# A change to a kernel

A Trainium2 kernel in raw Bass. Each change is traced through the code before it is run; then its result is given, and at the end why.

## The inputs

From the reference program:

~~~python
D_MODEL = 1024
BATCH = 1
SEQ = 512
DEPTH = 2
GRID_W = 64
CTX_LEN = 256
D_MIX = D_MODEL
HEAD_DIM = 64
POOL_GROUPS = 4
POOL_WINDOWS = (2, 4, 8, 16)
POOL_DIM = D_MIX // 4
POOL_GROUP_DIM = POOL_DIM // POOL_GROUPS
NA_HEADS = (D_MIX - POOL_DIM) // 2 // HEAD_DIM
NA_DIM = NA_HEADS * HEAD_DIM
NA_KH = 8
NA_KW = 16
RET_HEADS = (D_MIX - POOL_DIM - NA_DIM) // HEAD_DIM
RET_DIM = RET_HEADS * HEAD_DIM
RET_CHUNK = 128
D_FF = 2816
CONV_W = 3
ROPE_BASE = 10000.0
ROT_QUARTER = HEAD_DIM // 4
EPS = 1e-6
NEG_INF = -1e30
IN_SIZES = (POOL_DIM, NA_DIM, NA_DIM, NA_DIM, RET_DIM, RET_DIM, RET_DIM, RET_DIM)
IN_DIM = sum(IN_SIZES)
SPLIT_POINTS = tuple(int(s) for s in np.cumsum(IN_SIZES)[:-1])
DEPTH_2 = 1
MEM_TOKENS = 256
MLA_HEADS = 8
MLA_NOPE = 64
MLA_ROPE = 32
MLA_V = 64
MLA_Q_RANK = 256
MLA_KV_RANK = 128
Q_BLOCK = 128
HY_WIDTH = D_MODEL - MLA_HEADS * MLA_V
HY_ORDER = 2
HY_DIRS = 2
HY_BANDS = 16
HY_EMB = 1 + 2 * HY_BANDS
HY_FFN = 64
HY_TARGET = 1e-2
OFF_Q = 0
def setup_inputs(seed=0):
    out = dict(first_inputs(seed))
    for name, value in second_inputs(seed + 1).items():
        if name != "x":
            out[name + "_2"] = value
    return out
def setup_inputs(seed=0):
    import zlib
    import numpy as np
    out = dict(_drawn_inputs(seed))
    spreads = {}
    factors = {'norm1_g': 3.088,
     'na_rpb': 8.0,
     'ret_gn_g': 7.065,
     'norm2_g': 2.959,
     'conv_b': 2.903,
     'q_norm_g_2': 3.444,
     'hy_freq_2': 5.769,
     'attn_out_g_2': 3.779,
     'hy_out_g_2': 3.539,
     'cross_norm_g_2': 8.0,
     'mem_norm_g_2': 8.0,
     'ffn_norm_g_2': 2.827,
     'b_route_group_2': 23.953,
     'b_route_expert_2': 14.23,
     'final_norm_g_2': 7.795}
    for name, (base, spread) in spreads.items():
        noise = np.random.default_rng([zlib.crc32(name.encode()), seed]).standard_normal(out[name].shape)
        drawn = base * np.exp(spread * noise) if base else spread * noise
        out[name] = __import__('jax').numpy.asarray(drawn.astype(out[name].dtype))
    for name, factor in factors.items():
        out[name] = (out[name] * factor).astype(out[name].dtype)
    return out
~~~

## The kernel

This version passes the check below. Parts that the changes do not touch are left out, as marked.

~~~python
import contextlib
import dataclasses
import math
import numpy as np
import concourse.bass as bass
from concourse import mybir
from concourse.alu_op_type import AluOpType as ALU
F32 = mybir.dt.float32
F32R = mybir.dt.float32r
ACT = mybir.ActivationFunctionType
AX = mybir.AxisListType.X
P = 128
D = 1024
KT = D // P
S = 512
# ... lines 16 to 26 left out
STRIP = 2048
RING = 3
MLA_HEADS = 8
# ... lines 30 to 43 left out
MQ, MKV, MKR, HY = 0, 2, 3, 4
# ... lines 45 to 75 left out
PLAN = strip_plan()
STRIPS = len(PLAN)
WIDTH = [len(rows) // P * len(cols) for _, rows, cols in PLAN]
# ... lines 79 to 84 left out
        self.at, self.n = {}, 0
    def add(self, name, count):
        self.at[name] = self.n
# ... lines 88 to 156 left out
    swap = np.zeros((P, P), f)
    for q in range(64, 96):
        first = q < 80
# ... lines 160 to 166 left out
    weight = np.where(low == 0, 1.0, 2.0) / NFFT
    cos, sin = np.cos(angle(n, low)) * weight, np.sin(angle(n, low)) * weight
# ... lines 169 to 218 left out
    for i, ((name, l), rows, cols) in enumerate(PLAN):
# ... lines 220 to 241 left out
        self.sem = nc.alloc_semaphore(name)
        self.base = self.n = 0
    def up(self, by=1):
        self.n += by
        return self.sem
    def at(self, k):
        return self.base + k
    def now(self):
        return self.base + self.n
# ... lines 251 to 253 left out
def settle(engine, instruction, signal):
    instruction.then_inc(signal.up(), 1)
    engine.wait_ge(signal.sem, signal.now())
class Unit:
    def __init__(self, need, weight, tiles, partitions, width, rows=None, first=0, onto=False, carry=False):
        self.need, self.weight, self.tiles, self.rows, self.onto, self.carry = need, weight, tiles, rows, onto, carry
        self.partitions, self.width, self.first = partitions, width, first
        self.pieces = [(a, b) for a, b in ((first, min(first + width, 512)), (512, first + width)) if a < b]
class Deferred:
    def __init__(self, b, l, which, need_ctx, squares, rstd, rooms):
        self.b, self.l, self.which = b, l, which
        self.first = 0 if need_ctx else CTX
# ... lines 266 to 289 left out
        dst = self.squares[0] if k == 0 else self.squares[1 + (k - 1) % 3]
# ... lines 291 to 331 left out
        self.done, self.ready, self.sined = b.sig("features_done"), b.sig("reduced"), b.sig("sined")
# ... lines 333 to 382 left out
        for which, root in ((1, self.rstd), (0, self.first_rstd)):
# ... lines 384 to 407 left out
        settle(dve, dve.scalar_tensor_tensor(out=self.rstd, in0=self.areas[1], scalar=1.0 / D, in1=self.rstd, op0=ALU.mult, op1=ALU.add), varied)
# ... lines 409 to 446 left out
        return act.activation(self.b.rounded(self.rooms[k][1]), value, ACT.Identity, scale=gain)
# ... lines 448 to 472 left out
def tiles_in(width, *areas):
    return [a[:, i * width:(i + 1) * width] for a in areas for i in range(a.shape[1] // width)]
# ... lines 475 to 480 left out
    def __init__(self, b, first, count, bank, partial, resident=None):
        self.b, self.first, self.count, self.partial, self.resident = b, first, count, partial, resident
        self.partial_ps = [b.bank(0, 256), b.bank(1, 256)] if resident else [bank[:, 0:256]]
        self.sums_ps = b.bank(2, 256) if resident else bank[:, 256:512]
        self.copied, self.summed = b.sig("partial_copied"), b.sig("partial_summed")
        self.ends = []
# ... lines 487 to 521 left out
        ps = self.sums_ps[:, 0:4 * self.count].rearrange("p (m s) -> p m s", s=2)
# ... lines 523 to 533 left out
class Builder:
    def __init__(self, nc, t, out):
# ... lines 536 to 538 left out
        def alloc(name, cols, twin=False):
            at = (nc.sbuf_base + 31) // 32 * 32
            area = nc.alloc_sbuf_tensor(name, [P, cols], F32)[:, :]
# ... lines 542 to 548 left out
        self.ring = alloc("ring", (RING + 2) * STRIP, twin=True)
# ... lines 550 to 555 left out
        self.work = alloc("work", 10872, twin=True)
        self.ps = nc.alloc_psum_tensor("ps", [P, 4096], F32)[:, :]
# ... lines 558 to 570 left out
        self.ahead = self.turn = 0
        self.freed_at = []
        self.ramp, self.ramp_landed = self.work[:, 9728:10370], nc.alloc_semaphore("ramp_landed")
        self.hyena_landed = nc.alloc_semaphore("hyena_landed")
        self.swap_landed = nc.alloc_semaphore("swapped_tiles_landed")
        self.landed = [nc.alloc_semaphore(f"strip_landed_{i}") for i in range(RING)]
        self.done = self.sig("product_done")
    def sig(self, name):
        if name not in self.signals:
            self.signals[name] = Signal(self.nc, name)
        return self.signals[name]
    @contextlib.contextmanager
    def stage(self):
        with self.nc.Block(no_gpsimd_drain=True) as block:
            yield block
        for s in self.signals.values():
            s.close()
# ... lines 588 to 590 left out
    def bank(self, b, width=512, rows=P, first=0):
        return self.ps[first:first + rows, b * 512:b * 512 + width]
    def load_strips(self, sp, most=RING):
        until = min(len(self.freed_at) + most, STRIPS)
        for i in range(self.issued, until):
            if i >= RING:
                sp.wait_ge(self.done.sem, self.freed_at[i - RING])
            slot = i % RING
            sp.dma_start(self.ring[:, slot * STRIP:slot * STRIP + WIDTH[i]],
                         self.t["stream"][i, :, 0:WIDTH[i]]).then_inc(self.landed[slot], 16)
        self.issued = until
# ... lines 602 to 605 left out
    def rounded(self, area):
        return self.twins[area.tensor.name][:, area.offset:area.offset + area.shape[1]]
    def split_high(self, act, value, high):
        return act.activation(self.rounded(high), value, ACT.Copy)
    def high_of(self, n):
        return self.high[(n + self.turn) % 2][:, 0:WIDTH[n]]
# ... lines 612 to 616 left out
        self.ahead = count
# ... lines 618 to 633 left out
    def split_low(self, dve, value, high):
        return dve.tensor_tensor(self.rounded(value), value, self.rounded(high).bitcast(F32), ALU.subtract)
    def strips_freed(self, count):
        self.freed_at += [self.done.now()] * count
    def load(self, items):
        landed = self.sig("inputs_landed")
        with self.stage() as block:
            @block.scalar
            def _(act):
                for dst, src in items:
                    act.dma_start(dst, src).then_inc(landed.up(16), 16)
                act.wait_ge(landed.sem, landed.now())
        done, taken = self.done, self.sig("taken_by_vector")
    def project(self, units, strips, finish, sources, banks_each=1, prefetch=None, deferred=None, add=None, gpsimd=None,
                early=None, following_strip=False, loads=None, following_halves=False, after=None, beside=None, tiles_ahead=0):
        first = len(self.freed_at)
        done, taken = self.done, self.sig("taken_by_vector")
# ... lines 651 to 653 left out
        ahead, self.ahead = self.ahead, 0
        last_unit = {s: i for i, u in enumerate(units) for s in u.need}
        ends, evicted = [], []
# ... lines 657 to 660 left out
        def place(i):
            a = (i % slots) * banks_each * 512 + units[i].first
            return self.ps[0:units[i].partitions, a:a + units[i].width]
# ... lines 664 to 720 left out
            def _(sp):
                if loads:
                    loads(sp)
                self.load_strips(sp)
                if prefetch:
                    prefetch(sp)
# ... lines 727 to 775 left out
        self.ahead = int(following_strip)
    def attention(self, heads, nq, width, depth, q, k, v, outs, scale, tmp, modulation=None, prefetch=None, ahead=0, normed_pairs=None, paired=None,
# ... lines 778 to 780 left out
        exped, normed, turned = self.sig("exponentials"), self.sig("normalised"), self.sig("turned")
        copied, valued, stored = self.sig("turned_copied"), self.sig("valued"), self.sig("stored")
# ... lines 783 to 785 left out
        at = 4 * width
# ... lines 787 to 789 left out
        units = heads * nq
# ... lines 791 to 797 left out
        next_high = self.sig("next_high")
# ... lines 799 to 801 left out
        with self.stage() as block:
            @block.tensor
            def _(pe):
# ... lines 805 to 824 left out
                def values(h):
# ... lines 826 to 830 left out
                    for n in range(n_out):
# ... lines 832 to 834 left out
                        dst = outs(h)[n]
                        r0, rows = dst.base_partition(), dst.shape[0]
# ... lines 837 to 865 left out
            def _(sp):
                if prefetch:
                    prefetch(sp)
                self.load_strips(sp)
            @block.vector
            def _(dve):
# ... lines 872 to 882 left out
                def store(h):
# ... lines 884 to 888 left out
                    for n in range(n_out):
                        m = h * n_out + n
                        dve.wait_ge(valued.sem, valued.at(m + 1))
                        dst = outs(h)[n]
                        r0, rows = dst.base_partition(), dst.shape[0]
# ... lines 894 to 953 left out
    def start(self):
        landed, done = self.sig("inputs_landed"), self.sig("conditioned")
# ... lines 956 to 959 left out
            def _(sp):
                for i, (area, strip_landed) in enumerate(self.first_modulation):
                    sp.dma_start(area, self.t["first_modulation"][i]).then_inc(strip_landed, 16)
                self.load_strips(sp, 1)
                sp.dma_start(self.h, self.t["tokens"]).then_inc(self.sig("tokens_landed").up(16), 16)
                self.load_strips(sp)
            @block.scalar
            def _(act):
                for dst, src in ((self.vec, self.t["vectors"]), (self.base, self.t["base"])):
                    act.dma_start(dst, src).then_inc(landed.up(16), 16)
                act.wait_ge(landed.sem, landed.now())
                act.wait_ge(zeroed.sem, zeroed.at(1))
                act.activation(self.cond_kept, self.v("c", 0, 16).rearrange("p (k s) -> p k s", s=2), ACT.Silu)
                act.activation(self.cond[:, :, 0:2], self.v("c", 0, 16).rearrange("p (k s) -> p k s", s=2), ACT.Silu).then_inc(done.up(), 1)
                act.wait_ge(done.sem, done.now())
            @block.vector
            def _(dve):
                dve.memset(self.cond, 0.0).then_inc(zeroed.up(), 1)
    def modulation(self):
        work = ModulationProducts(self, 0, MOD_FIRST, self.bank(0), tiles_in(256, self.work[:, 0:512]), self.first_modulation)
# ... lines 980 to 982 left out
            def _(pe):
                for n in range(MOD_FIRST):
                    work.products(pe, n)
                work.sum(pe, MOD_FIRST - 1)
            @block.scalar
            def _(act):
                for n in range(MOD_FIRST):
                    work.copy(act, n)
                self.high_ahead(act, views)
                act.wait_ge(self.sig("tokens_landed").sem, 16)
            @block.vector
            def _(dve):
                self.low_ahead(dve, views)
                work.finish(dve)
    def input_projection(self, l, need_ctx):
# ... lines 998 to 1003 left out
        units = [Unit([m // 2], halves(m), range(KT), P, T + 2 if whole[m] else S + 2, first=0 if whole[m] else CTX) for m in range(NPX)]
        bias = self.small[:, 0:2 * NPX].rearrange("p (m s) -> p m s", s=2)
        def finish(dve, m, ps):
# ... lines 1007 to 1017 left out
        self.project(units, 12, finish, banks_each=2, sources=rooms, deferred=deferred, add=add)
    def pooling(self, l, need_ctx):
# ... lines 1020 to 1023 left out
        self.rope_table, table_landed = self.high[1][:, 0:1024], self.sig("table_landed")
        values = self.xn[:, 0:15 * 384].rearrange("p (n c) -> p n c", n=15)
        self.va, self.vr = values[:, 0:9, :], values[:, 9:15, :]
        turned, copied = self.sig("turned"), self.sig("turned_copied")
# ... lines 1028 to 1033 left out
        landed = self.sig("inputs_landed")
        step, ready = [self.sig("pool_step"), self.sig("vector_step")], [self.sig("pooled_0"), self.sig("pooled_1")]
        done = self.sig("product_done")
        def windows(eng, n):
# ... lines 1038 to 1042 left out
            for level in range(2 + 2 * n):
                dst = buf[n][(level + 1) % 4]
# ... lines 1045 to 1054 left out
            for a, b, o in runs:
                eng.tensor_tensor(buf[n][4][:, a:b], buf[n][4][:, a:b], px[:, n, a:b], ALU.subtract).then_inc(ready[n].up(), 1)
        with self.stage() as block:
            @block.sync
            def _(sp):
                sp.dma_start(inv, self.t["pool"].rearrange("p (n t) -> p n t", n=2)).then_inc(landed.up(16), 16)
                sp.dma_start(self.rope_table, self.t["rope"]).then_inc(table_landed.up(16), 16)
                sp.wait_ge(table_landed.sem, table_landed.now())
                sp.wait_ge(turned.sem, turned.at(15))
                for b in range(8):
                    to, of = slice(16 * b, 16 * b + 16), slice(16 * (b ^ 1), 16 * (b ^ 1) + 16)
                    sp.dma_start(px[to, NAV:NAV + 6, 0:S], px[of, RQ:RQ + 6, 0:S]).then_inc(self.swap_landed, 16)
            @block.scalar
            def _(act):
                for i in range(3):
                    act.activation(px[:, GATE + i, 0:gate_width], px[:, GATE + i, 0:gate_width], ACT.Silu)
                for n in range(15):
                    act.wait_ge(turned.sem, turned.at(n + 1))
                    act.activation(values[:, n, :], self.bank(4 + n % 4, 384), ACT.Copy).then_inc(copied.up(), 1)
            @block.gpsimd
            def _(pool):
                pool.wait_ge(landed.sem, landed.at(16))
                windows(pool, 0)
            @block.vector
            def _(dve):
                dve.tensor_tensor(centring, self.ident, self.group, ALU.subtract).then_inc(centred.up(), 1)
                dve.wait_ge(landed.sem, landed.at(16))
                windows(dve, 1)
                for n in range(2):
                    dve.wait_ge(done.sem, done.at(n + 1))
                    for a, b, o in runs:
                        dve.tensor_scalar(px[:, n, a:b], self.ps[:, n * 1024 + a:n * 1024 + b], self.v(("pool_scale", l), n), None, ALU.mult)
            @block.tensor
            def _(pe):
                for n, (tile, a) in enumerate(value_tiles):
                    if n >= 4:
                        pe.wait_ge(copied.sem, copied.at(n - 3))
# ... lines 1092 to 1097 left out
                            mm = pe.matmul(self.bank(4 + n % 4)[:, p * P:(p + 1) * P], px[:, tile + p, a:a + P], centring, start=True, stop=True)
                    mm.then_inc(turned.up(), 1)
                for n in range(2):
                    pe.wait_ge(ready[n].sem, ready[n].at(len(runs)))
                    for half in range(2):
                        r = slice(64 * half, 64 * half + 64)
                        for a, b, o in runs:
# ... lines 1105 to 1133 stand in the diff
        first, end = (MOD_FIRST, MOD_CONTEXT) if l == 0 else (MOD_SECOND, MOD_STRIPS)
        modulation = ModulationProducts(self, first, end - first, self.bank(7), tiles_in(256, w[:, 9216:9728]))
        conditioned = self.sig("conditioned")
        scored, tk = self.sig("scored"), self.sig("max_taken")
        exped, inverted, normed = self.sig("exponentials"), self.sig("sums_inverted"), self.sig("normalised")
        turned, copied, valued, stored = self.sig("turned"), self.sig("turned_copied"), self.sig("valued"), self.sig("stored")
        vstep, zeroed = self.sig("vector_step"), self.sig("zeroed")
        units, ahead = 12, 4
        bias_in = [self.sig(f"bias_landed_{i}") for i in range(ahead)]
        pbuf = [a.rearrange("p (e k) -> p e k", e=2) for a in tiles_in(1024, w[:, 0:3072], self.high[0][:, 0:1024])]
        cos, sin = self.rope_table[:, 0:S], self.rope_table[:, S:2 * S]
        rotated = self.sig("rotated")
        pt = w[:, 3072:5120].rearrange("p (u e t q) -> p u e t q", u=2, e=2, t=4)
        gt = w[:, 5120:9216].rearrange("p (u e k) -> p u e k", u=ahead, e=2)
        stat = self.small[:, 0:24].rearrange("p (u a e) -> p u a e", u=4, a=3)
        half = [slice(0, 64), slice(64, 128)]
# ... lines 1150 to 1152 left out
        local = [[va[:, first], va[:, first + 2]] for first in WINDOW]
        share = [range(u * modulation.count // units, (u + 1) * modulation.count // units) if modulation else () for u in range(units)]
        with self.stage() as block:
            @block.tensor
            def _(pe):
                def scores(u):
# ... lines 1159 to 1162 left out
                    for out, first in ((slice(0, 256), a), (slice(256, 512), S)):
# ... lines 1164 to 1167 left out
                def turn(u):
                    for e in range(2):
                        pe.wait_ge(normed.sem, normed.at(2 * u + e + 1))
                        if u >= 1:
                            pe.wait_ge(copied.sem, copied.at(2 * u + e - 1))
                        for t in range(4):
                            mm = pe.transpose(tps[e][:, t * P:(t + 1) * P], pbuf[u % 4][:, e, t * P:(t + 1) * P], self.ident)
                        mm.then_inc(turned.up(), 1)
                def values(u):
                    p, i = divmod(u, 4)
                    pe.wait_ge(copied.sem, copied.at(2 * u + 2))
# ... lines 1179 to 1204 left out
            def _(sp):
                if l == DEPTH - 1:
                    self.load_ramp(sp)
                self.load_strips(sp)
            @block.gpsimd
            def _(pool):
                pool.memset(gt[:, :, :, 256:512], 0.0).then_inc(zeroed.up(), 1)
                for u in range(units):
                    pool.wait_ge(inverted.sem, inverted.at(u + 1))
                    for e in range(2):
                        pool.tensor_scalar(pbuf[u % 4][:, e, :], pbuf[u % 4][:, e, :], stat[:, u % 4, 2, e:e + 1], None, ALU.mult).then_inc(normed.up(), 1)
            @block.vector
            def _(dve):
                def top(u):
                    dve.wait_ge(scored.sem, scored.at(u + 1))
                    dve.wait_ge(bias_in[u % ahead].sem, bias_in[u % ahead].at(16 * (u // ahead + 1)))
# ... lines 1221 to 1293 left out
    def context_attention(self):
        px, va = self.px, self.va
        def rows(h):
# ... lines 1297 to 1308 left out
    def retention(self, l, need_ctx):
        px, vr = self.px, self.vr
        w = self.work
        at = [0]
# ... lines 1313 to 1318 left out
        table = self.ramp
# ... lines 1320 to 1323 left out
        at[0] = 1560
# ... lines 1325 to 1333 left out
        landed, vstep = self.sig("inputs_landed"), self.sig("vector_step")
        powered, masked, scored = self.sig("powered"), self.sig("masked"), self.sig("scored")
        turned, decayed, updated = self.sig("turned"), self.sig("keys_decayed"), self.sig("state_updates")
# ... lines 1337 to 1559 left out
    def output_projection(self, src, segments, residual, prefetch=None, add=None, gpsimd=None, next_sources=None, tiles_ahead=0, rooms=None):
        width = segments[-1][1]
        units = [Unit([m // 2], halves(m), range(KT), P, width) for m in range(KT)]
        next_high, after = self.sig("next_high"), None
# ... lines 1564 to 1570 left out
        def finish(eng, i, ps):
            for a, b, gate in segments:
                if gate is None:
                    ins = eng.tensor_tensor(residual(i)[:, a:b], ps[:, a:b], residual(i)[:, a:b], ALU.add)
                else:
                    ins = eng.scalar_tensor_tensor(out=residual(i)[:, a:b], in0=ps[:, a:b], scalar=gate(i), in1=residual(i)[:, a:b],
                                                   op0=ALU.mult, op1=ALU.add)
            return ins
        self.project(units, 4, finish, banks_each=2, prefetch=prefetch, add=add, gpsimd=gpsimd, after=after,
                     following_strip=bool(next_sources), following_halves=bool(next_sources), tiles_ahead=tiles_ahead,
                     sources=[(src(k)[:, 0:width], room) for k, room in zip(range(KT), rooms or tiles_in(width, self.work))])
# ... lines 1582 to 1595 left out
        ahead, self.ahead = self.ahead, 0
# ... lines 1597 to 1603 left out
        done, evicted, shifted, convolved = self.sig("product_done"), self.sig("scaled"), self.sig("shifted"), self.sig("convolved")
# ... lines 1605 to 1607 left out
        low_x, high_x = ([self.rounded(s[part]) for s in deferred.rooms] for part in (0, 1))
        tiled = lambda a: a.rearrange("p (k c) -> p k c", k=KT)
        high_w = [tiled(self.rounded(self.high[0][:, c * 1024:(c + 1) * 1024])) for c in range(2)]
        first = len(self.freed_at)
# ... lines 1612 to 1620 left out
        next_high = self.sig("next_high")
# ... lines 1622 to 1627 left out
            def _(pool):
                pool.memset(w[:, 0:4 * 772], 0.0).then_inc(zeroed.up(), 1)
# ... lines 1630 to 1651 left out
            def _(sp):
                self.load_strips(sp)
# ... lines 1654 to 1743 left out
    def ffn_down(self, l, need_ctx):
        width = T if need_ctx else S
        g, segments = self.g, self.gates(l, 5, need_ctx)
        units = [Unit([2 * m, 2 * m + 1], lambda w, j: w[j // 11].rearrange("p (k c) -> p k c", k=FT // 2)[:, j % 11, :], range(FT), P, width)
                 for m in range(KT)]
        def finish(eng, i, ps):
            for a, b, gate in segments:
                ins = eng.scalar_tensor_tensor(out=self.h[:, i, a:b], in0=ps[:, a:b], scalar=gate(i), in1=self.h[:, i, a:b],
                                               op0=ALU.mult, op1=ALU.add)
            return ins
        last = l == DEPTH - 1
        sources, tiles_ahead = self.down_sources(l, width)
# ... lines 1756 to 1779 left out
        settle(eng, eng.scalar_tensor_tensor(out=arg, in0=k, scalar=-two_pi_hi, in1=arg, op0=ALU.mult, op1=ALU.add), vstep)
        settle(eng, eng.scalar_tensor_tensor(out=arg, in0=k, scalar=-two_pi_lo, in1=arg, op0=ALU.mult, op1=ALU.add), vstep)
# ... lines 1782 to 1785 left out
        for dst, src in ((w[:, 10240:10240 + S + 5], self.t["hyena"]), (w[0:65, 6144:8192], self.t["filter"]), (w[:, 8192:10240], self.t["decay"]),
                         (w[:, 0:6144], self.t["dft"])):
            sp.dma_start(dst, src).then_inc(self.hyena_landed, 16)
    def hyena_filters(self):
# ... lines 1790 to 1795 left out
        norm, next_high = self.pair_norm, self.sig("next_high")
        h = self.features
        ex = [self.xn[:, 1536 + i * S:1536 + (i + 1) * S] for i in range(2)]
        done, vstep = self.sig("product_done"), self.sig("vector_step")
# ... lines 1800 to 1891 left out
    def second_projection(self):
        p2, norm = self.bigs(0, 16, S), self.pair_norm
# ... lines 1894 to 1899 left out
        def finish(eng, i, ps):
            n = 96 if i == MKR else P
            return eng.tensor_tensor(p2[0:n, i, :], ps, norm.rstd[0:n, :], ALU.mult)
# ... lines 1903 to 1910 left out
    def hyena(self):
        p2, u = self.p2, self.xns(4, 3 * S)
# ... lines 1913 to 1916 left out
        done, vstep, conv, turned = self.sig("product_done"), self.sig("vector_step"), self.sig("convolved"), self.sig("turned")
        copied, centre, skip_in = self.sig("copied"), self.sig("centred"), self.sig("inputs_landed")
# ... lines 1919 to 1924 left out
            def _(sp):
                sp.dma_start(skip, self.t["skip"]).then_inc(skip_in.up(16), 16)
                sp.wait_ge(skip_in.sem, skip_in.at(16))
# ... lines 1928 to 1978 left out
        tmp = [self.work[:, 6144 + i * S:6144 + (i + 1) * S] for i in range(4)]
# ... lines 1980 to 1982 left out
        with self.stage() as block:
            @block.tensor
            def _(pe):
                for o in range(2):
                    for m in range(4):
                        for half in range(2):
# ... lines 1989 to 1993 left out
                            mm.then_inc(done.up(), 1)
# ... lines 1995 to 2004 left out
            def _(act):
                for n, tiles in enumerate(latent):
                    act.activation(latent_rstd[n], latent_rstd[n], ACT.Exp, scale=-0.5)
                    for m in tiles:
                        gain = self.v("q_g", m - MQ) if m != MKV else self.v("kv_g")
                        act.activation(p2[:, m, :], p2[:, m, :], ACT.Identity, scale=gain).then_inc(gained.up(), 1)
                for k in range(KT):
                    act.activation(self.x[:, k, :], self.x[:, k, :], ACT.Identity, scale=self.v("final_g", k)).then_inc(gained.up(), 1)
# ... lines 2013 to 2024 left out
            def _(dve):
# ... lines 2026 to 2030 left out
                for o in range(2):
                    sp = self.spectra[:, o]
                    for m in range(4):
                        dve.wait_ge(done.sem, done.at(8 * o + 2 * m + 2))
                        re, im = self.bank(2 * m), self.bank(2 * m + 1)
                        kc, ks, kd = sp[:, m, :], sp[:, 4 + m, :], sp[:, 8 if m == 0 else m, :]
                        a, b = tmp[2 * (m % 2)], tmp[2 * (m % 2) + 1]
# ... lines 2038 to 2043 left out
                    for j in range(2):
# ... lines 2045 to 2049 left out
                        dve.wait_ge(vstep.sem, vstep.now() - 1)
                        dve.tensor_tensor(kept[j], kept[j], other, ALU.add).then_inc(vstep.up(), 1)
                        dve.wait_ge(vstep.sem, vstep.now() - 1)
                        dve.tensor_tensor(kept[j + 2], kept[j + 2], other, ALU.subtract).then_inc(vstep.up(), 1)
                        for t in (j, j + 2):
                            dve.wait_ge(vstep.sem, vstep.now() - (t == j))
                            dve.tensor_tensor(z[t], kept[t], u[:, t, o * S:(o + 1) * S], ALU.mult).then_inc(gated.up(), 1)
                    if o == 0:
                        dve.wait_ge(gated.sem, gated.at(4))
                        fold()
        self.mix = self.bigs(8192, 8, S)
# ... lines 2061 to 2073 stand in the diff
                dve.wait_ge(rooted.sem, rooted.at(1))
                settle(dve, dve.reciprocal(rs, rs), vstep)
                for t in range(4):
                    dve.tensor_scalar(z[t], z[t], rs[:, t:t + 1], None, ALU.mult).then_inc(normed.up(), 1)
                self.low_ahead(dve, views)
                for i in range(4):
                    dve.wait_ge(turned.sem, turned.at(i + 1))
                    dve.tensor_scalar(self.mix[:, 4 + i, 0:256], self.bank(i)[:, 0:256], self.v("hyout_g", i), None, ALU.mult)
                    dve.tensor_scalar(self.mix[:, 4 + i, 256:512], self.bank(i)[:, 256:512][:, ::-1], self.v("hyout_g", i), None, ALU.mult)
            @block.tensor
            def _(pe):
                pe.wait_ge(normed.sem, normed.at(4))
                for i in range(4):
# ... lines 2087 to 2124 stand in the diff
            MLA_HEADS, 4, S, 1,
            q=lambda h, i: [q[0:96, h, i * P:(i + 1) * P]],
            k=lambda h: [[(0, S, kk[0:96, h, :])]],
            v=lambda h, j, n: v[:, j, h * 64:(h + 1) * 64],
            outs=lambda h: [mix[rows(h), h // 2, :]],
            scale=96 ** -0.5, tmp=self.work, prefetch=self.load_memory, ahead=2,
            paired=Paired(lambda p: mix[:, p, :], tiles_in(2048, self.big[:, 2048:6144])),
            next_tiles=[(10 + 4 * i, 1, mix[:, 4 + i, :], room) for i, room in enumerate(self.hyena_high())],
            normed_pairs=NormedPairs(lambda p: mix[:, p, :], tiles_in(S, self.work[:, 6144:7168]), self.work[:, 7168:7680]))
    def hyena_high(self):
        return tiles_in(S, self.work[:, 8448:10496])
    def load_memory(self, sp):
        self.memory, self.memory_landed = self.bigs(0, KT, 256), self.nc.alloc_semaphore("memory_landed")
        sp.dma_start(self.memory, self.t["memory"]).then_inc(self.memory_landed, 16)
    def mixed_projection(self):
        mix, w = self.mix, self.work
        half_strip = lambda m: lambda s, j: s[0].rearrange("p (k c) -> p k c", k=4)[:, j, m % 4 * P:(m % 4 + 1) * P]
        units = [Unit([m // 4], half_strip(m), range(4), P, S, carry=True) for m in range(KT)]
        units += [Unit([2 + m // 4], half_strip(m), range(4, 8), P, S, onto=True) for m in range(KT)]
        rooms = list(zip([mix[:, k, :] for k in (4, 5, 6, 7, 0, 1, 2, 3)], self.hyena_high() + tiles_in(S, w[:, 0:4 * S])))
        next_high = self.sig("next_high")
        self.stream_squares, self.memory_squares = w[:, 7680:8192], w[:, 8192:8448]
        passing, memory_passing = tiles_in(S, w[:, 4096:5632]), tiles_in(256, w[:, 5632:6400])
        squared, added = self.sig("squared"), self.sig("squares_added")
        def finish(eng, i, ps):
            x = self.x[:, i - KT, :]
            return eng.tensor_tensor(x, ps, x, ALU.add)
        def square(act, i):
# ... lines 2153 to 2155 left out
            src, total, passes = (self.memory, self.memory_squares, memory_passing) if i < KT else (self.x, self.stream_squares, passing)
            if m >= 4:
                act.wait_ge(added.sem, added.at(i // KT * 7 + m - 3))
            act.activation(total if m == 0 else passes[(m - 1) % 3], src[:, m, :], ACT.Square).then_inc(squared.up(), 1)
            if i < KT:
                memory_norm.high(act, i).then_inc(next_high.up(), 1)
        def after(dve, i):
            if i < KT:
                dve.wait_ge(next_high.sem, next_high.at(i + 1))
                memory_norm.low(dve, i)
        def add_squares(pool):
            for i in range(2 * KT):
                m = i % KT
                total, passes = (self.memory_squares, memory_passing) if i < KT else (self.stream_squares, passing)
# ... lines 2170 to 2180 left out
    def memory_attention(self):
# ... lines 2182 to 2184 left out
        units, dst = [], []
# ... lines 2186 to 2196 left out
        def finish(dve, i, ps):
            if KT <= i < 2 * KT:
                return dve.tensor_scalar(dst[i], ps, token_rstd[:, i % 2:i % 2 + 1], None, ALU.mult)
            return dve.tensor_tensor(dst[i], ps, memory_rstd if i < KT else stream_rstd, ALU.mult)
# ... lines 2201 to 2215 left out
        squared, added, landed = self.sig("squared"), self.sig("squares_added"), self.sig("inputs_landed")
        def prefetch(sp):
# ... lines 2218 to 2232 left out
    def route(self):
        w, x = self.route_weights, self.x
        tokens = self.work[:, 0:4 * D].rearrange("p (t c) -> p t c", t=4)
        tmp = self.work[:, 4 * D:7168]
# ... lines 2237 to 2244 left out
        e_in, one_1, one_2, rest, weight = take(4, 8), take(4, 8), take(4, 8), take(4, 8), take(4, 8)
        self.comb, chosen_1, chosen_2, chosen, ranked_at = take(4, 32), take(4, 32), take(4, 32), take(4, 32), take(4, 32)
        comb = self.comb
        top, total, v1, v2, p1, p2, m, rstd = (take(4) for _ in range(8))
# ... lines 2249 to 2257 left out
        done, vstep, exped, ready = self.sig("product_done"), self.sig("vector_step"), self.sig("exponentials"), self.sig("argued")
        turned, token_copied, stored = self.sig("turned"), self.sig("gated"), self.sig("outputs_stored")
# ... lines 2260 to 2387 left out
            def _(pool):
                pool.wait_ge(stored.sem, stored.at(16))
                pool.wait_ge(slotted.sem, slotted.at(1))
                self.sparse.gather(pool, 0)
                self.sparse.gather(pool, 1)
            @block.sync
            def _(sp):
                self.sparse.load_beside_routing(sp)
# ... lines 2396 to 2401 left out
            def _(sp):
                with sp.If(flag(sp) == 0):
                    sparse.sync(sp)
                with sp.Else():
                    dense.sync(sp)
            @block.tensor
            def _(pe):
                with pe.If(flag(pe) == 0):
                    sparse.tensor(pe)
                with pe.Else():
                    dense.tensor(pe)
            @block.scalar
            def _(act):
                with act.If(flag(act) == 0):
                    sparse.scalar(act)
                with act.Else():
                    dense.scalar(act)
            @block.vector
            def _(dve):
                with dve.If(flag(dve) == 0):
                    sparse.vector(dve)
                with dve.Else():
                    dense.vector(dve)
            @block.gpsimd
            def _(pool):
                with pool.If(flag(pool) == 0):
                    sparse.gpsimd(pool)
                with pool.Else():
                    dense.gpsimd(pool)
    def finish(self):
        rows = self.big[:, 8192:16384].rearrange("p (e t c) -> p e t c", e=2, t=4)
# ... lines 2433 to 2436 left out
        turned, summed, squared, rooted = self.sig("turned"), self.sig("summed"), self.sig("squared"), self.sig("rooted")
# ... lines 2438 to 2454 left out
            def _(pool):
                for t in range(4):
                    pool.wait_ge(self.sparse.shares_landed[t], 16)
                    pool.tensor_tensor(rows[:, 0, t, :], rows[:, 0, t, :], rows[:, 1, t, :], ALU.add).then_inc(paired.up(), 1)
# ... lines 2459 to 2477 left out
            def _(act):
                act.activation(self.small[:, 124:125], self.ones[:, 0:1], ACT.Sqrt)
                for t in range(4):
                    act.wait_ge(summed.sem, summed.at(t + 1))
                    settle(act, act.activation(sq[t % 2], y[:, t, :], ACT.Square, accum_out=ss[:, t:t + 1]), squared)
                    act.activation(rs[:, t:t + 1], ss[:, t:t + 1], ACT.Sqrt, scale=1.0 / D, bias=EPS).then_inc(rooted.up(), 1)
            @block.sync
            def _(sp):
                for t in range(4):
                    sp.wait_ge(ready.sem, ready.at(t + 1))
                    sp.dma_start(self.out[t * P:(t + 1) * P, :], y[:, t, :]).then_inc(stored.up(16), 16)
                sp.wait_ge(stored.sem, stored.at(64))
# ... lines 2490 to 2509 left out
class DenseExperts:
    turns = EXPERTS // 2
    def __init__(self, b):
# ... lines 2513 to 2525 left out
        (self.summed, self.rooted, self.inverted, self.normed, self.comb_turned, self.comb_copied, self.comb_stored) = (
            nc.alloc_semaphore("dense_" + n) for n in ("summed", "rooted", "inverted", "normed", "combine_turned", "combine_copied", "combine_stored"))
        (self.up_done, self.silued, self.hidden_done, self.down_done, self.added, self.weighed) = (
            nc.alloc_semaphore("dense_" + n) for n in ("up_done", "silu_done", "hidden_done", "down_done", "added", "silu_weighed"))
# ... lines 2530 to 2632 left out
class SparseExperts:
    pairs = EXPERTS // 2
    def __init__(self, b):
# ... lines 2636 to 2650 left out
        self.stored = [nc.alloc_semaphore(f"rows_stored_{i}") for i in range(2)]
# ... lines 2652 to 2788 left out
~~~

## The check

Each version is built for the chip and then run in the instruction-level simulator with its race detector on. The run must end, and the outputs must be finite and agree with the reference within bounds. A version can fail by a data race, a semaphore race, a deadlock, NaN or inf, wrong values, a read of memory that it has not written, or a refusal by the build. The simulator fills memory that was never written with NaN and refuses most reads of bytes that still belong to an earlier tile.

## Change 1, to the kernel above

~~~diff
--- before.py
+++ after.py
@@ -1105,29 +1105,6 @@
                             mm = pe.matmul(self.ps[r, n * 1024 + a:n * 1024 + b], self.v(("pool_w", l), 64 * n, 64)[r, :],
                                            buf[n][4][r, a:b], start=True, stop=True)
                     mm.then_inc(done.up(), 1)
-    def _rotate(self, tiles, rows, table, tmp):
-        r = slice(0, rows)
-        cos, sin, swap = table[:, 0:S], table[:, S:2 * S], table[:, 2 * S:2 * S + P]
-        done, turned, cosined = self.sig("product_done"), self.sig("sines_taken"), self.sig("cosines_taken")
-        with self.stage() as block:
-            @block.tensor
-            def _(pe):
-                for i, t in enumerate(tiles):
-                    if i >= 8:
-                        pe.wait_ge(turned.sem, turned.at(i - 7))
-                    pe.matmul(self.ps[r, i % 8 * 512:i % 8 * 512 + S], swap[r, r], t, start=True, stop=True).then_inc(done.up(), 1)
-            @block.gpsimd
-            def _(pool):
-                for i, t in enumerate(tiles):
-                    pool.wait_ge(done.sem, done.at(i + 1))
-                    pool.tensor_tensor(t, t, cos[r, :], ALU.mult).then_inc(cosined.up(), 1)
-            @block.vector
-            def _(dve):
-                for i, t in enumerate(tiles):
-                    dve.wait_ge(done.sem, done.at(i + 1))
-                    settle(dve, dve.tensor_tensor(tmp[i % 2][r, :], self.ps[r, i % 8 * 512:i % 8 * 512 + S], sin[r, :], ALU.mult), turned)
-                    dve.wait_ge(cosined.sem, cosined.at(i + 1))
-                    dve.tensor_tensor(t, t, tmp[i % 2][r, :], ALU.add)
     def neighbourhood(self, l):
         px, va = self.px, self.va
         w = self.work
@@ -2061,13 +2038,27 @@
         squared, rooted, normed = self.sig("squared"), self.sig("rooted"), self.sig("normalised")
         ss, rs = self.small[:, 0:4], self.small[:, 4:8]
         views = self.split_ahead(2)
+        next_high, lows_made, table_landed = self.sig("next_high"), self.sig("low_parts_made"), self.sig("table_landed")
+        self.latent_high = tiles_in(S, self.work[:, 0:3 * S])
+        self.latent_table = self.work[:, 8192:9344]
         with self.stage() as block:
+            @block.sync
+            def _(sp):
+                sp.dma_start(self.latent_table, self.t["rope96"]).then_inc(table_landed.up(16), 16)
+                sp.wait_ge(table_landed.sem, table_landed.at(16))
+            @block.gpsimd
+            def _(pool):
+                for i, m in enumerate((MQ, MQ + 1, MKV)):
+                    pool.wait_ge(next_high.sem, next_high.at(i + 1))
+                    settle(pool, self.split_low(pool, p2[:, m, :], self.latent_high[i]), lows_made)
             @block.scalar
             def _(act):
                 for t in range(4):
                     act.activation(tmp[t], z[t], ACT.Square, accum_out=ss[:, t:t + 1]).then_inc(squared.up(), 1)
                 act.wait_ge(squared.sem, squared.at(4))
                 act.activation(rs, ss, ACT.Sqrt, scale=1.0 / S, bias=EPS).then_inc(rooted.up(), 1)
+                for i, m in enumerate((MQ, MQ + 1, MKV)):
+                    self.split_high(act, p2[:, m, :], self.latent_high[i]).then_inc(next_high.up(), 1)
                 self.high_ahead(act, views)
             @block.vector
             def _(dve):
@@ -2087,38 +2078,92 @@
                     for t in range(4):
                         mm = pe.transpose(self.bank(i)[:, t * P:(t + 1) * P], z[t][:, i * P:(i + 1) * P], self.ident)
                     mm.then_inc(turned.up(), 1)
+    def latent_queries_and_keys(self, q, kk, v):
+        p2, table = self.p2, self.latent_table
+        r = slice(0, 96)
+        cos, sin, exchange = table[:, 0:S], table[:, S:2 * S], table[:, 2 * S:2 * S + P]
+        sines = [self.work[r, 3 * S + i * S:3 * S + (i + 1) * S] for i in range(2)]
+        first, self.ahead = len(self.freed_at), 0
+        high_w = [self.rounded(self.high_of(first + s)) for s in range(2)]
+        low_w = [self.rounded(self.ring[:, (first + s) % RING * STRIP:(first + s) % RING * STRIP + WIDTH[first + s]]) for s in range(2)]
+        high_x = [self.rounded(a) for a in self.latent_high]
+        low_x = [self.rounded(p2[:, m, :]) for m in (MQ, MQ + 1, MKV)]
+        passes = [(high_w, low_x), (high_w, high_x), (low_w, high_x)]
+        units = [(kind, h) for h in range(MLA_HEADS) for kind in "qk"] + [("v", t) for t in range(4)]
+        dst = {"q": lambda h: q[r, h, :], "k": lambda h: kk[0:64, h, :], "v": lambda t: v[:, t, :]}
+        turned_tiles = [p2[r, MKR, :]] + [q[r, h, :] for h in range(MLA_HEADS)]
+        done, copied, exchanged = self.done, self.sig("copied"), self.sig("rows_exchanged")
+        sines_taken, cosines_taken, rotated = self.sig("sines_taken"), self.sig("cosines_taken"), self.sig("rotated")
+        ends = []
+        def place(n):
+            return self.bank(n % 5)[0:{"q": 96, "k": 64, "v": P}[units[n][0]], :]
+        with self.stage() as block:
+            @block.tensor
+            def _(pe):
+                def product(n):
+                    kind, h = units[n]
+                    if n >= 5:
+                        pe.wait_ge(copied.sem, copied.at(n - 4))
+                    for i, (w, x) in enumerate(passes):
+                        if kind == "q":
+                            for j in range(2):
+                                weight = w[0].rearrange("p (k c) -> p k c", k=2)[:, j, h * 96:(h + 1) * 96]
+                                mm = pe.matmul(place(n), weight, x[j], start=i == 0 and j == 0, stop=i == 2 and j == 1)
+                        elif kind == "k":
+                            mm = pe.matmul(place(n), w[1][:, h * 64:(h + 1) * 64], x[2], start=i == 0, stop=i == 2)
+                        else:
+                            mm = pe.matmul(place(n), x[2][:, h * P:(h + 1) * P], w[1][:, 512:1024], start=i == 0, stop=i == 2)
+                    mm.then_inc(done.up(), 1)
+                    ends.append(done.now())
+                def exchange_rows(s):
+                    if s >= 1:
+                        pe.wait_ge(copied.sem, copied.at(2 * s - 1))
+                    if s >= 3:
+                        pe.wait_ge(sines_taken.sem, sines_taken.at(s - 2))
+                    pe.matmul(self.bank(5 + s % 3)[r, :], exchange[r, r], turned_tiles[s], start=True, stop=True).then_inc(exchanged.up(), 1)
+                exchange_rows(0)
+                for h in range(MLA_HEADS):
+                    product(2 * h)
+                    if h == MLA_HEADS - 1:
+                        self.strips_freed(1)
+                    product(2 * h + 1)
+                    if h >= 1:
+                        exchange_rows(h)
+                product(16)
+                exchange_rows(MLA_HEADS)
+                for n in range(17, 20):
+                    product(n)
+                self.strips_freed(1)
+            @block.sync
+            def _(sp):
+                self.load_strips(sp)
+            @block.scalar
+            def _(act):
+                for n, (kind, h) in enumerate(units):
+                    act.wait_ge(done.sem, ends[n])
+                    act.activation(dst[kind](h), place(n), ACT.Copy).then_inc(copied.up(), 1)
+                    if n >= 12:
+                        if n == 12:
+                            act.wait_ge(rotated.sem, rotated.at(1))
+                        act.activation(kk[64:96, n - 12, :], p2[64:96, MKR, :], ACT.Copy)
+            @block.gpsimd
+            def _(pool):
+                for s, tile in enumerate(turned_tiles):
+                    pool.wait_ge(exchanged.sem, exchanged.at(s + 1))
+                    pool.tensor_tensor(tile, tile, cos[r, :], ALU.mult).then_inc(cosines_taken.up(), 1)
+            @block.vector
+            def _(dve):
+                for s, tile in enumerate(turned_tiles):
+                    dve.wait_ge(exchanged.sem, exchanged.at(s + 1))
+                    settle(dve, dve.tensor_tensor(sines[s % 2], self.bank(5 + s % 3)[r, :], sin[r, :], ALU.mult), sines_taken)
+                    dve.wait_ge(cosines_taken.sem, cosines_taken.at(s + 1))
+                    dve.tensor_tensor(tile, tile, sines[s % 2], ALU.add).then_inc(rotated.up(), 1)
     def latent_attention(self):
-        p2, mix = self.p2, self.mix
-        table, landed = self.work[:, 8192:9344], self.sig("inputs_landed")
-        def load_table(sp):
-            sp.dma_start(table, self.t["rope96"]).then_inc(landed.up(16), 16)
-            sp.wait_ge(landed.sem, landed.at(16))
+        mix = self.mix
         q = self.bigs(12288, MLA_HEADS, S)
         kk = self.xns(MLA_HEADS, S)
         v = self.xns(4, S, 4096)
-        units, dst = [], []
-        for h in range(MLA_HEADS):
-            units.append(Unit([0], lambda w, j, h=h: w[0].rearrange("p (k c) -> p k c", k=2)[:, j, h * 96:(h + 1) * 96], [0, 1], 96, S))
-            dst.append(q[0:96, h, :])
-        for h in range(MLA_HEADS):
-            units.append(Unit([1], lambda w, j, h=h: w[0][:, h * 64:(h + 1) * 64], [2], 64, S))
-            dst.append(kk[0:64, h, :])
-        for t in range(4):
-            units.append(Unit([1], lambda w, j: w[0][:, 512:1024], [2], P, S, slice(t * P, (t + 1) * P)))
-            dst.append(v[:, t, :])
-        def finish(eng, i, ps):
-            if eng is self.nc.scalar:
-                return eng.activation(dst[i], ps, ACT.Copy)
-            return eng.tensor_copy(dst[i], ps)
-        self.project(units, 2, finish, prefetch=load_table,
-                     sources=[(p2[:, m, :], self.work[:, i * S:(i + 1) * S]) for i, m in enumerate((MQ, MQ + 1, MKV))])
-        tmp = [self.work[:, i * S:(i + 1) * S] for i in range(2)]
-        self._rotate([q[0:96, h, :] for h in range(MLA_HEADS)] + [p2[0:96, MKR, :]], 96, table, tmp)
-        with self.stage() as block:
-            @block.vector
-            def _(dve):
-                for h in range(MLA_HEADS):
-                    dve.tensor_copy(kk[64:96, h, :], p2[64:96, MKR, :])
+        self.latent_queries_and_keys(q, kk, v)
         def rows(h):
             return slice(64 * (h % 2), 64 * (h % 2) + 64)
         self.attention(
~~~

### Trace

1. Hunks in order.
 - Hunk 1 removes `_rotate` (a stage with tensor, gpsimd and vector parts).
 - Hunk 2 works in the hyena normalising stage. It adds a sync DMA of `rope96` into `work[:, 8192:9344]`, three ACT `split_high` into `work[:, 0:1536]` with `next_high`, and three Pool `split_low` in place on `p2` tiles MQ, MQ+1 and MKV with `low_parts_made`.
 - Hunk 3 adds `latent_queries_and_keys`: 20 products in banks 0-4, 9 exchanges in banks 5-7, signals `copied`, `rows_exchanged`, `sines_taken`, `cosines_taken`, `rotated`, and buffers q, kk, v and sines at `work[0:96, 1536:2560]`.
 - Hunk 4 drops the `project` call, the `_rotate` call and the DVE copy stage in `latent_attention`.

2. Callers of `_rotate`. The only printed call is the one that hunk 4 removes. The `load_table` wait on `inputs_landed` goes with its DMA; the replacement waits `table_landed.at(16)` after `up(16)`. One DMA adds 16, so the wait is for the full count. The removed `turned` and `cosined` waits lived wholly inside `_rotate`. Closed.

3. Normalising stage, the halves of p2. ACT writes `latent_high[i]` and increments `next_high` to 1, 2, 3. Pool waits `at(i + 1)`, then computes `p2 - high` into p2. Can Pool overwrite p2 before ACT has read it? No: the increment sits on the ACT instruction that reads it, and `pool.wait_ge(next_high.sem, next_high.at(i + 1))` closes that. `settle` then makes Pool wait for 1, 2, 3 of its own completions, so `no_gpsimd_drain=True` leaves no write pending at the block's end. Pool touches only SBUF, which is legal for it.

4. Could `high_ahead` or `low_ahead` also use `next_high` or `low_parts_made`? Their bodies are left out. The printed `next_high` uses concern source tiles: `mixed_projection` raises it beside its `memory_norm.high` calls. ACT issues the three tile splits first, so counts 1 to 3 come from them in any case. Nothing printed raises `low_parts_made` elsewhere.

5. Is the space free one stage earlier? Printed residents of `work` in this stage: `tmp` at 6144:8192, which ACT uses as the Square output. The new high tiles are 0:1536, formerly `dft` (0:6144), whose matmuls are in earlier stages. The table is 8192:9344, once `decay` (8192:10240), loaded for the filters, and in the stage before `skip` and `latent_rstd[0]`. The position of `z` is left out (lines 1980-1982), and z is live here: DVE scales it and PE transposes it. No printed line puts z in either range. This stays an open risk, not a finding.

6. Who last wrote p2 MQ, MQ+1, MKV? The preceding stage applies `act.activation(p2[:, m, :], ..., scale=gain)` with `gained`; consumers of `gained` are left out. The old `project` read the same tiles with no printed wait on those writers either, but that alone proves nothing. What is printed is a block boundary between writer and new reader.

7. Shapes in the latent stage. The q strip: `rearrange("p (k c) -> p k c", k=2)` as before, columns up to 8*96 = 768 per k tile. Second strip: keys 8*64 = 512, values 512:1024. q output is 96x512, k 64x512, v 128x512 with stationary `x[2][:, h*P:(h+1)*P]`. Each fits one bank of 512 fp32. The passes are high*low, high*high, low*high, the three terms of a split product. Start is set only at i=0, j=0, stop at i=2 with j=1 for q. Each bank has one group at a time, so a `first_mm` clear, which the PSUM page of the Trainium skill says covers the whole 2 KiB bank in the written quadrants, hits no open neighbour.

8. Which strips? `first = len(self.freed_at)`; `views = self.split_ahead(2)` in the stage before prepared two strips, with none freed between. `high_of(first+s)` alternates two high tiles of the same turn, and `low_w` takes `(first+s) % RING` slots, where `split_low` leaves the low part in place. `self.ahead` is set to 0, matching what `project` does at entry. Closed as far as printed.

9. Products by hand. n=0..4 need no wait. n=5 uses bank 0 and waits `copied.at(1)`, the copy of product 0. n=12 uses bank 2, waits at(8), copy of product 7, bank 2. n=19 uses bank 4, waits at(15), copy of 14, bank 4. ACT waits `ends[n]`, filled by the tensor part, which is written first; done is raised only by products, so `ends[n]` is base+n+1. Exact.

10. Exchanges. s=0 reads p2 MKR, written in an earlier stage, into bank 5. s=1 waits `copied.at(1)`: q head 0 is product 0. s=3 reuses bank 5 and waits `copied.at(5)` (product 4, head 2) and `sines_taken.at(1)`. s=8 waits `copied.at(15)` (product 14, head 7) and `sines_taken.at(6)` (s=5, bank 7), and writes bank 7. Exact.

11. Rotation in place. Pool multiplies the tile only after `exchanged.at(s + 1)`, attached to the matmul reading it. DVE reads PSUM and sin, settles, waits `cosines_taken.at(s + 1)`, then adds. Does ACT or Pool collide with DVE on a bank? Pool has no PSUM operand, ACT stays in 0-4, DVE in 5-7. `sines[s % 2]` at s+2 overwrites what the add at s read; between them stands the settled instruction of s+1 on the strict FIFO vector queue, and the tensor_tensor of s+2 follows its completion. Both SBUF inputs of the add begin at partition 0, so the quadrant hazard does not arise. Every q tile is read by no later product, so in-place change harms nothing.

12. Rope rows of keys. ACT at n=12 waits `rotated.at(1)`, then copies `p2[64:96, MKR]` for heads 0..7 at n=12..19. Eight heads are covered, and `rotated` 1 is the s=0 tile, which is MKR. Rows 64:96 are disjoint from the 0:64 rows. Source and output both start at 64.

13. Deadlock? Product 17 needs copied 13, which is ACT's copy n=12, issued before its wait for `rotated`. `rotated` 1 needs only exchange 0, Pool and DVE, all ahead of any product dependence. Exchange 8 comes after product 16 and needs copy 14; ACT reaches it after `rotated` 1. No cycle.

14. Strip reuse. The first strip is freed after product 14 (`done` 15), when the last q product is done; k and v read only strip 2. The second is freed after product 19 (`done` 20). The sync part is written after the tensor part, so `freed_at` is complete and strip first+3 waits for `done` 15, first+4 for 20. In-place low parts are therefore not overwritten early. Both waits are met by existing increments.

15. Reading space: sines 1536:2560 lie clear of latent high 0:1536 and of the table. kk is xn 0:4096, v is 4096:6144, q is big 12288:16384, mix 8192:12288, p2 0:8192: disjoint. `u` in xn is last read in the hyena stages. The table has 1152 columns, and `exchange` takes 1024:1152. The last Pool result is waited on by DVE, so the missing Pool drain is harmless.

16. Weighing. Every printed count, bank and slot agrees, and no illegal operand appears. The riskiest new access is Pool's in-place low part of p2, closed by `pool.wait_ge(next_high.sem, next_high.at(i + 1))` and `settle`. The remaining doubt is the unprinted place of z against the earlier writes to `work`, and the signals inside the ahead helpers. The forecast is that the version passes.

Verdict before the run: it passes the check (chance of passing: 77 in 100).

### Result

The version passed the check. It also gave the right result on a Trainium2 chip.

## Why change 1 passed

A near version failed with a data race:

~~~text
RaceCondition: Single-core race (core 0)
READ(big_rounded_50) without proper synchronization with prior op WRITE(big_rounded_50) which is Pool instruction #112, but this READ is only synchronized with Pool instructions through #111.
Prior Instruction I-17631 :  PL TensorTensor wait:S[next_high]>=32 out=[dt.float32r@big_rounded_50_set:[[17664, 128], [1, 512]]] in=[dt.float32@big_set:[[17664, 128], [1, 512]], dt.float32@work_rounded_52_set:[[10872, 128], [1, 512]]] op=AluOpType.subtract 
[cut]
~~~

From that version to this one:

~~~diff
--- before.py
+++ after.py
@@ -1106,27 +1106,4 @@
                                            buf[n][4][r, a:b], start=True, stop=True)
                     mm.then_inc(done.up(), 1)
-    def _rotate(self, tiles, rows, table, tmp):
-        r = slice(0, rows)
-        cos, sin, swap = table[:, 0:S], table[:, S:2 * S], table[:, 2 * S:2 * S + P]
-        done, turned, cosined = self.sig("product_done"), self.sig("sines_taken"), self.sig("cosines_taken")
-        with self.stage() as block:
-            @block.tensor
-            def _(pe):
-                for i, t in enumerate(tiles):
-                    if i >= 8:
-                        pe.wait_ge(turned.sem, turned.at(i - 7))
-                    pe.matmul(self.ps[r, i % 8 * 512:i % 8 * 512 + S], swap[r, r], t, start=True, stop=True).then_inc(done.up(), 1)
-            @block.gpsimd
-            def _(pool):
-                for i, t in enumerate(tiles):
-                    pool.wait_ge(done.sem, done.at(i + 1))
-                    pool.tensor_tensor(t, t, cos[r, :], ALU.mult).then_inc(cosined.up(), 1)
-            @block.vector
-            def _(dve):
-                for i, t in enumerate(tiles):
-                    dve.wait_ge(done.sem, done.at(i + 1))
-                    settle(dve, dve.tensor_tensor(tmp[i % 2][r, :], self.ps[r, i % 8 * 512:i % 8 * 512 + S], sin[r, :], ALU.mult), turned)
-                    dve.wait_ge(cosined.sem, cosined.at(i + 1))
-                    dve.tensor_tensor(t, t, tmp[i % 2][r, :], ALU.add)
     def neighbourhood(self, l):
         px, va = self.px, self.va
@@ -2062,5 +2039,5 @@
         ss, rs = self.small[:, 0:4], self.small[:, 4:8]
         views = self.split_ahead(2)
-        next_high, table_landed = self.sig("next_high"), self.sig("table_landed")
+        next_high, lows_made, table_landed = self.sig("next_high"), self.sig("low_parts_made"), self.sig("table_landed")
         self.latent_high = tiles_in(S, self.work[:, 0:3 * S])
         self.latent_table = self.work[:, 8192:9344]
@@ -2074,5 +2051,5 @@
                 for i, m in enumerate((MQ, MQ + 1, MKV)):
                     pool.wait_ge(next_high.sem, next_high.at(i + 1))
-                    self.split_low(pool, p2[:, m, :], self.latent_high[i])
+                    settle(pool, self.split_low(pool, p2[:, m, :], self.latent_high[i]), lows_made)
             @block.scalar
             def _(act):
~~~

The riskiest access is Pool's in-place write of the low parts into `p2` tiles MQ, MQ + 1 and MKV, which PE reads in the next stage as `low_x`. Inside the normalising stage, `pool.wait_ge(next_high.sem, next_high.at(i + 1))` keeps Pool behind the ACT instruction that reads the same tile. At the end of the stage nothing drains Pool, because the block is opened with `no_gpsimd_drain=True`. What holds the stage open is `settle(pool, self.split_low(...), lows_made)`: it puts `low_parts_made` on each write and makes Pool wait for it before leaving.

The near version called `self.split_low(pool, ...)` bare. Its message names that write: a Pool TensorTensor subtract, instruction #112, into `big_rounded_50`, reading `big` and `work_rounded_52`. The later READ was synchronized with Pool only through #111. The message cuts the reader; it is likely a PE matmul using `low_x`. The message does not say which of the three tiles was hit.

The deciding rule comes from the message and the code: an undrained Pool write must be covered by a wait, as `settle` gives here, before another engine reads it. In the latent stage, DVE's wait on `cosines_taken` does the same for Pool's multiplies. The near version on a chip: not run.

The trace in hindsight. The forecast was right. Step 3 decided it: it named `settle` and tied it to `no_gpsimd_drain=True`, which is the fault of the near version. Recounted: product 12 uses bank 2 and waits for copy 7, product 19 uses bank 4 and waits for copy 14, exchange 8 uses bank 7 and waits for `sines_taken` 6, and the strips are freed at `done` 15 and 20; all agree. Steps 1 and 2 miscount the hunks: the diff has three, and what they call hunk 4 is the end of the third; nothing in the argument rests on it. Steps 4, 5, 6 and 8 leaned on left-out lines: the ahead helpers, the place of `z`, the consumers of `gained`, and the split views. The pass shows no fault from these in the simulator, and the chip run gave the right result.

To carry over. When in-place work moves to Pool in a stage built with `no_gpsimd_drain=True` and another engine reads the result in the next stage, check that each last Pool write carries an increment that some engine waits on before the block ends, or that the reader waits on before the read starts.
